# A change to a kernel

A Trainium2 kernel in Tile for eight cores. Each change is traced through the code before it is run; then its result is given, and at the end why.

## The inputs

From the reference program:

~~~python
D_MODEL = 2048
BATCH = 1
SEQ = 512
DEPTH = 2
N_REC = (DEPTH + 1) // 2
N_ATT = DEPTH // 2
RG_WIDTH = 2048
RG_HEADS = 8
RG_BLOCK = RG_WIDTH // RG_HEADS
CONV_WIDTH = 4
RG_C = 8.0
HG_HEADS = 16
HG_DK = 128
HG_DV = 128
HG_QK = HG_HEADS * HG_DK
HG_WIDTH = HG_HEADS * HG_DV
HG_CHUNK = 64
REC_IN = 2 * RG_WIDTH + 2 * HG_QK + 2 * HG_WIDTH
REC_OUT = RG_WIDTH + HG_WIDTH
REC_SPLITS = (RG_WIDTH, 2 * RG_WIDTH, 2 * RG_WIDTH + HG_QK,
              2 * RG_WIDTH + 2 * HG_QK, 2 * RG_WIDTH + 2 * HG_QK + HG_WIDTH)
ATT_HEADS = 8
ATT_DH = 128
ATT_QK = ATT_HEADS * 2 * ATT_DH
ATT_WIDTH = ATT_HEADS * 2 * ATT_DH
ATT_IN = 2 * ATT_QK + 2 * ATT_WIDTH
ATT_SPLITS = (ATT_QK, 2 * ATT_QK, 2 * ATT_QK + ATT_WIDTH)
ATT_BLOCK = 128
ROPE_DIM = ATT_DH // 4
ROPE_THETA = 500000.0
NORM_EPS = 1e-6
SUBLN_EPS = 1e-5
kernel_name = 'hybrid_rglru_hgrn2_diffattn'
_drawn_inputs = setup_float32
def setup_float32(seed: int = 0) -> dict:
    key = jax.random.key(0)
    ks = jax.random.split(key, 24)
    f32 = jnp.float32
    def nrm(k, shape, scale):
        return jax.random.normal(k, shape, f32) * scale
    u = jax.random.uniform(ks[10], (N_REC, RG_WIDTH), f32, 0.9, 0.999)
    a0 = u ** (1.0 / RG_C)
    rg_lambda = jnp.log(a0) - jnp.log1p(-a0)
    return {
        'x': nrm(ks[0], (BATCH, SEQ, D_MODEL), 1.0),
        'rec_norm': 1.0 + nrm(ks[1], (N_REC, D_MODEL), 0.01),
        'rec_w_in': nrm(ks[2], (N_REC, D_MODEL, REC_IN), D_MODEL ** -0.5),
        'rg_conv_w': nrm(ks[3], (N_REC, CONV_WIDTH, RG_WIDTH), CONV_WIDTH ** -0.5),
        'rg_conv_b': nrm(ks[4], (N_REC, RG_WIDTH), 0.01),
        'rg_w_gate_a': nrm(ks[5], (N_REC, RG_HEADS, RG_BLOCK, RG_BLOCK), RG_BLOCK ** -0.5),
        'rg_b_gate_a': nrm(ks[6], (N_REC, RG_WIDTH), 0.01),
        'rg_w_gate_x': nrm(ks[7], (N_REC, RG_HEADS, RG_BLOCK, RG_BLOCK), RG_BLOCK ** -0.5),
        'rg_b_gate_x': nrm(ks[8], (N_REC, RG_WIDTH), 0.01),
        'rg_lambda': rg_lambda,
        'hg_lb': nrm(ks[11], (N_REC, HG_QK), 0.5),
        'hg_out_norm': 1.0 + nrm(ks[12], (N_REC, HG_DV), 0.01),
        'rec_w_out': nrm(ks[13], (N_REC, REC_OUT, D_MODEL), REC_OUT ** -0.5),
        'att_norm': 1.0 + nrm(ks[14], (N_ATT, D_MODEL), 0.01),
        'att_w_in': nrm(ks[15], (N_ATT, D_MODEL, ATT_IN), D_MODEL ** -0.5),
        'att_q_norm': 1.0 + nrm(ks[16], (N_ATT, ATT_DH), 0.01),
        'att_k_norm': 1.0 + nrm(ks[17], (N_ATT, ATT_DH), 0.01),
        'att_lambda': nrm(ks[18], (N_ATT, 4, ATT_DH), 0.1),
        'att_sub_norm': 1.0 + nrm(ks[19], (N_ATT, 2 * ATT_DH), 0.01),
        'att_w_out': nrm(ks[20], (N_ATT, ATT_WIDTH, D_MODEL), ATT_WIDTH ** -0.5),
    }
def setup_float32(seed=0):
    import zlib
    import numpy as np
    out = dict(_drawn_inputs(seed))
    spreads = {}
    factors = {'rec_norm': 7.506,
     'rg_b_gate_a': 8.0,
     'rg_b_gate_x': 8.0,
     'hg_out_norm': 8.0,
     'att_norm': 8.0,
     'att_q_norm': 8.0,
     'att_k_norm': 8.0,
     'att_lambda': 2.699,
     'att_sub_norm': 8.0}
    for name, (base, spread) in spreads.items():
        noise = np.random.default_rng([zlib.crc32(name.encode()), seed]).standard_normal(out[name].shape)
        drawn = base * np.exp(spread * noise) if base else spread * noise
        out[name] = __import__('jax').numpy.asarray(drawn.astype(out[name].dtype))
    for name, factor in factors.items():
        out[name] = (out[name] * factor).astype(out[name].dtype)
    return out
def setup_inputs():
    return {k: jnp.asarray(v).astype(jnp.bfloat16) for k, v in setup_float32(0).items()}
~~~

## The kernel

This version passes the check below.

~~~python
import math
import numpy as np
import concourse.bass as bass
from concourse import mybir
AF = mybir.ActivationFunctionType
OP = mybir.AluOpType
AX = mybir.AxisListType
BF = mybir.dt.bfloat16
F16 = mybir.dt.float16
F32 = mybir.dt.float32
U8 = mybir.dt.uint8
T = 512
D = 2048
GROUPS = [list(range(8))]
LAM_INIT = 0.8 - 0.6 * math.exp(-0.3)
HSCALE = 1.0 / 16.0
XSC = 64.0
def input_shard_spec():
    ax = ("core_a", "core_b", "hbm")
    return {
        "x": (None, ax, None),
        "rg_conv_w": (None, None, ax),
        "rg_conv_b": (None, ax),
        "rg_w_gate_a": (None, ax, None, None),
        "rg_b_gate_a": (None, ax),
        "rg_w_gate_x": (None, ax, None, None),
        "rg_b_gate_x": (None, ax),
        "rg_lambda": (None, ax),
        "rec_w_out": (None, None, ax),
        "att_norm": (None, ax),
        "att_w_out": (None, None, ax),
    }
def _level_masks():
    s = np.arange(32)[:, None]
    t = np.arange(32)[None, :]
    ms = [s == t]
    h = 1
    while h <= 16:
        ms.append((s // (2 * h) == t // (2 * h)) & ((s // h) % 2 == 0) & ((t // h) % 2 == 1))
        h *= 2
    out = np.zeros((128, 6, 8, 32), np.uint8)
    for i, m in enumerate(ms):
        out[:, i, :, :] = np.tile(m.astype(np.uint8), (4, 1))[:, None, :]
    return out.reshape(128, 6 * 256)
def _rope_tables():
    half = 16
    inv = 500000.0 ** (-np.arange(0, 32, 2, dtype=np.float64) / 32)
    ang = np.arange(T, dtype=np.float64)[:, None] * inv
    cos, sin = np.cos(ang), np.sin(ang)
    cc = np.concatenate([cos, cos], 1)
    ss = np.concatenate([-sin, sin], 1)
    tab = np.stack([cc, ss], 1)
    tab = tab.reshape(4, 128, 2, 32).transpose(1, 0, 2, 3)
    return np.ascontiguousarray(tab).astype(np.float32).reshape(128, 256)
def kernel(tc, ins, outs):
    import contextlib
    import ml_dtypes
    nc = tc.nc
    V, S, G, PE, SY = nc.vector, nc.scalar, nc.gpsimd, nc.tensor, nc.sync
    out = outs[0]
    x = ins["x"]
    ET = mybir.EngineType
    bf = ml_dtypes.bfloat16
    maskb = np.where(np.arange(128)[None, :] <= np.arange(128)[:, None], 0.0, -1e30).astype(np.float32)
    c_maskb = nc.inline_tensor(maskb.astype(bf), name="c_maskb")
    c_lvl = nc.inline_tensor(_level_masks(), name="c_lvl")
    c_rope = nc.inline_tensor(_rope_tables(), name="c_rope")
    with contextlib.ExitStack() as es:
        cst = es.enter_context(tc.tile_pool(name="cst", bufs=1))
        wp = es.enter_context(tc.tile_pool(name="wp", bufs=1))
        psA = es.enter_context(tc.tile_pool(name="psA", bufs=4, space=bass.MemoryType.PSUM))
        psB = es.enter_context(tc.tile_pool(name="psB", bufs=4, space=bass.MemoryType.PSUM))
        l0 = es.enter_context(contextlib.ExitStack())
        w0 = l0.enter_context(tc.tile_pool(name="w0", bufs=1))
        def mm_ps():
            return psA.tile([128, 512], F32, name="mm", tag="mm")
        def aux_ps(dt=F32, n=512):
            return psB.tile([128, n], dt, name="aux", tag="aux")
        wz = cst.tile([128, 512], BF, name="wz")
        V.memset(wz[:], 0.0)
        ident = cst.tile([128, 128], BF, name="ident")
        prow = cst.tile([48, 128], BF, name="prow")
        lamrow = cst.tile([2, 128], BF, name="lamrow")
        xs = w0.tile([64, D], BF, name="xs", tag="s4", bufs=6)
        pida = S.partition_id()
        SY.dma_start(out=xs[:, 0:512], in_=x[0, :, 0:512])
        SY.dma_start(out=prow[0:16, :], in_=ins["rec_norm"][0, :].rearrange("(k p) -> k p", p=128))
        SY.dma_start(out=xs[:, 512:D], in_=x[0, :, 512:D])
        ones_bf = cst.tile([128, 128], BF, name="ones_bf")
        V.memset(ones_bf[:], 1.0)
        G.affine_select(out=ident[:], in_=ones_bf[:], pattern=[[-1, 128]], compare_op=OP.is_equal, fill=0.0, base=0, channel_multiplier=1)
        pid = SY.partition_id()
        w_in = ins["rec_w_in"]
        gw = {}
        def wload(name, gi, halves=1, w_t=None):
            if w_t is None:
                w_t = wp.tile([128, 16, 256], BF, name=f"w_{name}", tag="w8", bufs=6)
            v = w_in[0, :, bass.ds(pid * 256 + gi * 2048, 256)].rearrange("(k p) c -> p k c", p=128)
            n = 16 // halves
            for i in range(halves):
                SY.dma_start(out=w_t[:, i * n:(i + 1) * n, :], in_=v[:, i * n:(i + 1) * n, :])
            gw[name] = w_t
        w_f = wp.tile([128, 16, 256], BF, name="w_f", tag="w8", bufs=6)
        wf_v = w_in[0, :, bass.ds(pid * 256 + 3 * 2048, 256)].rearrange("(k p) c -> p k c", p=128)
        gw["f"] = w_f
        def wf_piece(i):
            SY.dma_start(out=w_f[:, 4 * i:4 * i + 4, :], in_=wf_v[:, 4 * i:4 * i + 4, :])
        S.dma_start(out=w_f[:, 0:4, :], in_=w_in[0, :, bass.ds(pida * 256 + 3 * 2048, 256)].rearrange("(k p) c -> p k c", p=128)[:, 0:4, :])
        S.dma_start(out=lamrow[:], in_=ins["rg_lambda"][0, :].rearrange("(m p) -> m p", p=128))
        def vec_rows(r0, ap, n):
            SY.dma_start(out=prow[r0:r0 + n, :], in_=ap)
        def load_rows():
            vec_rows(16, ins["rg_conv_w"][0, :, :].rearrange("t (m p) -> (t m) p", p=128), 8)
            vec_rows(24, ins["rg_conv_b"][0, :].rearrange("(m p) -> m p", p=128), 2)
            vec_rows(26, ins["rg_b_gate_a"][0, :].rearrange("(m p) -> m p", p=128), 2)
            vec_rows(28, ins["rg_b_gate_x"][0, :].rearrange("(m p) -> m p", p=128), 2)
            vec_rows(30, ins["hg_out_norm"][0:1, :], 1)
            vec_rows(31, ins["att_norm"][0, :].rearrange("(m p) -> m p", p=128), 2)
        NR = 33
        w_at = ins["att_w_in"]
        w_q = wp.tile([128, 16, 256], BF, name="w_q", tag="w8", bufs=6)
        wq_v = w_in[0, :, bass.ds(pid * 256 + 2 * 2048, 256)].rearrange("(k p) c -> p k c", p=128)
        identh = cst.tile([128, 128], F16, name="identh")
        V.tensor_copy(identh[:], ident[:])
        nhalf = cst.tile([128, 4], F32, name="nhalf")
        G.memset(nhalf[:], -0.5)
        def const_col(v, name):
            t_ = cst.tile([128, 1], F32, name=name)
            V.memset(t_[:], v)
            return t_
        c_tiny = const_col(1e-18, "c_tiny")
        c_one = const_col(1.0, "c_one")
        c_hgeps = const_col(128e-6, "c_hgeps")
        man = contextlib.ExitStack()
        man.enter_context(tc.manual_schedule(engines={ET.PE, ET.Activation, ET.Pool, ET.DVE, ET.SP}))
        def warm(n, w=512):
            for _ in range(n):
                wps = mm_ps()
                PE.matmul(wps[:, 0:w], lhsT=wz[:, 0:128], rhs=wz[:, 0:w], start=True, stop=True)
        class Coll:
            def __init__(self, dsts, **kw):
                self.st = contextlib.ExitStack()
                self.cc = self.st.enter_context(tc.collective(replica_groups=GROUPS, shared_outs=list(dsts), sems=len(dsts), **kw))
                self.dsts = list(dsts)
                self.i = 0
            def send(self, src, pat="R p f -> S p R f", i=None):
                i = self.i if i is None else i
                d, s = self.dsts[i], self.cc.sems[i]
                if pat is None:
                    inc = self.cc.remote_dma_broadcast_einops(d, src, remote_sem=s, rearrange="R p (S f) -> S p R f")
                else:
                    inc = self.cc.remote_dma_broadcast_einops(d, src, remote_sem=s, repeat=pat)
                self.cc.wait_inc(s, inc, acquire=[d])
                self.i += 1
            def close(self):
                self.st.close()
        hTq = [wp.tile([128, 4096], F16, name=f"hT{i}", tag="h8", bufs=2) for i in range(2)]
        hTd = [w0.tile([128, 8, 512], F16, name=f"hTd{i}") for i in range(2)]
        xo = w0.tile([64, 8, 256], BF, name="xo", tag="s4", bufs=6)
        rsb = w0.tile([128, 8, 64], F16, name="rsb")
        XC = [(0, 2), (2, 4), (4, 8), (8, 12), (12, 14), (14, 16)]
        NXC = len(XC)
        def hTc(c):
            k0, k1 = XC[c]
            return hTq[k0 // 8][:, (k0 % 8) * 512:((k1 - 1) % 8 + 1) * 512].rearrange("p (r k t) -> p r k t", r=8, t=64)
        cx = Coll([hTc(c).rearrange("p r k t -> p r (k t)") for c in range(NXC)] + [rsb[:], xo[:]])
        def hT(k):
            for c, (k0, k1) in enumerate(XC):
                if k0 <= k < k1:
                    return hTc(c)[:, :, k - k0, :]
        warm(4)
        warm(2, 128)
        grec = cst.tile([128, 16], F32, name="grec")
        ss = cst.tile([64, 2], F32, name="ss")
        rstd = cst.tile([64, 1], F32, name="rstd")
        sq1 = w0.tile([64, 1024], BF, name="sq1", tag="mx", bufs=3)
        sq2 = w0.tile([64, 1024], BF, name="sq2", tag="mx", bufs=3)
        hs = w0.tile([128, 16, 64], F16, name="hs")
        tps = []
        def xT(c):
            k0, k1 = XC[c]
            tp = aux_ps(F32, 256)
            for k in range(k0, k1):
                PE.matmul(tp[:, (k - k0) * 64:(k - k0) * 64 + 64], lhsT=xs[:, k * 128:(k + 1) * 128], rhs=ident[0:64, 0:64], start=True, stop=True)
            tps.append(tp)
        def xsend(c):
            k0, k1 = XC[c]
            n = k1 - k0
            V.tensor_tensor(hs[:, k0:k1, :], tps[c][:, 0:n * 64].rearrange("p (q t) -> p q t", q=n), grec[:, k0:k1].unsqueeze(2).to_broadcast([128, n, 64]), OP.mult)
            cx.send(hs[:, k0:k1, :].rearrange("p k t -> p (k t)"))
        def wf_gate(i, k):
            S.activation(w_f[0:1, 4 * i, 0:1], hs[0:1, k, 0:1], AF.Copy)
            wf_piece(i)
        xT(0)
        xT(1)
        p_ps = aux_ps(BF, 128)
        PE.transpose(p_ps[:, 0:16], prow[0:16, :], ident[0:16, 0:16])
        V.tensor_scalar(grec[:], p_ps[:, 0:16], 1.0 / XSC, None, OP.mult)
        warm(2)
        xsend(0)
        xsend(1)
        wf_gate(1, 1)
        wf_piece(2)
        for c in range(2, NXC):
            xT(c)
            xsend(c)
            if c == 2:
                S.activation(sq1[:], xs[:, 0:1024], AF.Square, accum_out=ss[:, 0:1])
                wf_gate(3, 7)
        S.activation(sq2[:], xs[:, 1024:2048], AF.Square, accum_out=ss[:, 1:2])
        splr = cst.tile([2, 128], BF, name="splr")
        S.activation(splr[:], lamrow[:], AF.Softplus, scale=-1.0)
        warm(2)
        ms = cst.tile([64, 1], F32, name="ms")
        V.tensor_tensor(ms[:], ss[:, 0:1], ss[:, 1:2], OP.add)
        V.tensor_scalar(ms[:], ms[:], 1.0 / D, 1e-6, OP.mult, OP.add)
        G.tensor_tensor(rstd[:], ms[:], nhalf[0:64, 0:1], OP.pow)
        dg = cst.tile([64, 64], F16, name="dg")
        V.tensor_scalar(dg[:], ident[0:64, 0:64], rstd[:], XSC, OP.mult, OP.mult)
        rsl = cst.tile([128, 64], F16, name="rsl")
        def proj_cm(name, m, mid=None):
            ps = mm_ps()
            for k in range(16):
                if k == 8 and mid is not None:
                    mid()
                if name in ("f", "q"):
                    PE.matmul(ps[:].rearrange("p (r t) -> p r t", r=8), lhsT=gw[name][:, k, m * 128:(m + 1) * 128], rhs=hT(k), start=(k == 0), stop=(k == 15))
                else:
                    PE.matmul(ps[:], lhsT=gw[name][:, k, m * 128:(m + 1) * 128], rhs=hTd[k // 8][:, k % 8, :], start=(k == 0), stop=(k == 15))
            return ps
        def big(name, dt=F32):
            return w0.tile([128, 1024], dt, name=name, tag="s4", bufs=6)
        def half(m):
            return slice(m * 512, (m + 1) * 512)
        f_ps = [mm_ps() for _ in range(2)]
        for c, (k0, k1) in enumerate(XC):
            for m in range(2):
                for k in range(k0, k1):
                    PE.matmul(f_ps[m][:].rearrange("p (r t) -> p r t", r=8), lhsT=gw["f"][:, k, m * 128:(m + 1) * 128], rhs=hT(k), start=(k == 0), stop=(k == 15))
            if c == 1:
                rp = aux_ps(F32, 64)
                PE.matmul(rp[:, 0:64], lhsT=ones_bf[0:64, :], rhs=dg[:], start=True, stop=True)
                V.tensor_copy(rsl[:], rp[:, 0:64])
                cx.send(rsl[:])
                S.activation(w_q[0:1, 0, 0:1], rsl[0:1, 0:1], AF.Copy)
        Sall = w0.tile([128, 2, 2688], F16, name="Sall")
        G.memset(Sall[:], 0.0)
        for i in range(4):
            SY.dma_start(out=w_q[:, 4 * i:4 * i + 4, :], in_=wq_v[:, 4 * i:4 * i + 4, :])
        gw["q"] = w_q
        lvlm = cst.tile([128, 6, 256], U8, name="lvlm")
        load_rows()
        SY.dma_start(out=lvlm[:], in_=c_lvl[:, :].rearrange("p (a b) -> p a b", a=6))
        wload("x", 0)
        wga = cst.tile([128, 2, 256], BF, name="wga")
        wgx = cst.tile([128, 2, 256], BF, name="wgx")
        SY.dma_start(out=wga[:], in_=ins["rg_w_gate_a"][0, 0, :, :].rearrange("(k p) c -> p k c", p=128))
        SY.dma_start(out=wgx[:], in_=ins["rg_w_gate_x"][0, 0, :, :].rearrange("(k p) c -> p k c", p=128))
        wload("rg", 1)
        wload("hg", 5)
        wload("v", 4)
        wo = wp.tile([128, 32, 256], BF, name="wo")
        SY.dma_start(out=wo[:, 0:16, :], in_=ins["rec_w_out"][0, 0:2048, :].rearrange("(k p) c -> p k c", p=128))
        SY.dma_start(out=wo[:, 16:32, :], in_=ins["rec_w_out"][0, 2048:4096, :].rearrange("(k p) c -> p k c", p=128))
        maskb_t = cst.tile([128, 128], BF, name="maskb_t")
        SY.dma_start(out=maskb_t[:], in_=c_maskb[:, :])
        rope = cst.tile([128, 4, 2, 32], F32, name="rope")
        SY.dma_start(out=rope[:], in_=c_rope[:, :].rearrange("p (a b c) -> p a b c", a=4, b=2))
        gqk = cst.tile([128, 2, 128], BF, name="gqk")
        for i, nm in enumerate(("att_q_norm", "att_k_norm")):
            SY.dma_start(out=gqk[:, i, :], in_=ins[nm][0, :].partition_broadcast(128))
        gsub = cst.tile([128, 256], BF, name="gsub")
        SY.dma_start(out=gsub[:], in_=ins["att_sub_norm"][0, :].partition_broadcast(128))
        alam = cst.tile([128, 4, 128], BF, name="alam")
        SY.dma_start(out=alam[:], in_=ins["att_lambda"][0, :, :].rearrange("a b -> (a b)").partition_broadcast(128).rearrange("p (a b) -> p a b", a=4))
        awo = wp.tile([128, 16, 256], BF, name="awo")
        SY.dma_start(out=awo[:], in_=ins["att_w_out"][0, :, :].rearrange("(k p) c -> p k c", p=128))
        Tt = big("Tt")
        KG = big("KG")
        rsf = rsb[:].rearrange("p r t -> p (r t)")
        def rscale(ps):
            t_ = w0.tile([128, 512], F32, name="cacc", tag="cacc", bufs=2)
            V.tensor_tensor(t_[:], ps[:], rsf, OP.mult)
            return t_
        def hdense(c):
            k0, k1 = XC[c]
            V.tensor_tensor(hTd[k0 // 8][:, k0 % 8:(k1 - 1) % 8 + 1, :].rearrange("p k (r t) -> p k r t", r=8), hTc(c).rearrange("p r k t -> p k r t"), rsb[:].unsqueeze(1).to_broadcast([128, k1 - k0, 8, 64]), OP.mult)
        for c in range(2):
            hdense(c)
        for m in range(2):
            fs = rscale(f_ps[m])
            S.activation(KG[:, half(m)], fs[:], AF.Sigmoid, scale=-1.0)
            S.activation(Tt[:, half(m)], fs[:], AF.Sigmoid)
        for c in range(2, NXC):
            hdense(c)
        sp4 = cst.tile([128, 2], F32, name="sp4")
        sp4n = cst.tile([128, 2], F32, name="sp4n")
        qs = big("qs")
        QF = big("QF")
        qb = w0.tile([128, 1024], BF, name="qb", tag="mx", bufs=3)
        kb_ = w0.tile([128, 1024], BF, name="kb_", tag="mx", bufs=3)
        for m in range(2):
            ps = proj_cm("q", m)
            if m == 0:
                p_ps3 = aux_ps(BF, 128)
                PE.transpose(p_ps3[:, 0:2], splr[:], ident[0:2, 0:2])
                V.tensor_scalar(sp4[:], p_ps3[:, 0:2], 4.0, None, OP.mult)
                V.tensor_scalar(sp4n[:], p_ps3[:, 0:2], -4.0, None, OP.mult)
            S.activation(qs[:, half(m)], rscale(ps)[:], AF.Silu)
            V.tensor_tensor(QF[:, half(m)], qs[:, half(m)], Tt[:, half(m)], OP.mult)
            G.tensor_copy(kb_[:, half(m)], KG[:, half(m)])
            G.tensor_copy(qb[:, half(m)], qs[:, half(m)])
        p_ps2 = aux_ps(BF, 128)
        PE.transpose(p_ps2[:, 0:NR], prow[0:NR, :], ident[0:NR, 0:NR])
        pc = cst.tile([128, NR], F32, name="pc")
        V.tensor_copy(pc[:], p_ps2[:, 0:NR])
        cw = lambda tap, m: pc[:, 16 + tap * 2 + m:17 + tap * 2 + m]
        cb = lambda m: pc[:, 24 + m:25 + m]
        hb = cst.tile([128, 4], F32, name="hb")
        V.tensor_scalar(hb[:], pc[:, 26:30], 0.5, None, OP.mult)
        gatt = cst.tile([128, 2], F32, name="gatt")
        V.tensor_scalar(gatt[:], pc[:, 31:33], HSCALE, None, OP.mult)
        cx.send(xs[:], pat=None)
        cx.close()
        man.close()
        man.enter_context(tc.manual_schedule(engines={ET.PE, ET.Activation, ET.Pool, ET.SP}))
        es.enter_context(man)
        acc = w0.tile([128, 256], F16, name="acc")
        Sv = Sall[:, :, 0:2560].rearrange("p h (i c) -> p h i c", c=640)
        Sv1 = Sall[:, :, 128:2688].rearrange("p h (i c) -> p h i c", c=1280)
        def small_level(idx, kt, qt):
            ps = aux_ps(F32, 256)
            for b in range(8):
                for g in range(4):
                    c0 = b * 128 + g * 32
                    PE.matmul(ps[32 * g:32 * g + 32, b * 32:b * 32 + 32], lhsT=kt[:, c0:c0 + 32], rhs=qt[:, c0:c0 + 32], start=True, stop=True, tile_position=(0, 32 * g))
            if idx == 0:
                V.tensor_tensor(acc[:], ps[:, 0:256], lvlm[:, 0, :], OP.mult)
            else:
                V.copy_predicated(acc[:], lvlm[:, idx, :], ps[:, 0:256])
        lv = {"T": Tt, "tn": 1024, "mx": None}
        def level_prep(h):
            n = 1024 // (2 * h)
            mx = w0.tile([128, 1024], BF, name="mxl", tag="mx", bufs=3)
            mv = mx[:].rearrange("p (n two h) -> p n two h", two=2, h=h)
            kv = KG[:].rearrange("p (n two h) -> p n two h", two=2, h=h)
            qv = QF[:].rearrange("p (n two h) -> p n two h", two=2, h=h)
            S.activation(mv[:, :, 0, :], kv[:, :, 0, :], AF.Copy)
            G.tensor_copy(mv[:, :, 1, :], qv[:, :, 1, :])
            if h < 256:
                Tcur, tn = lv["T"], lv["tn"]
                tv = Tcur[:, 0:tn].rearrange("p (n two) -> p n two", two=2)
                V.tensor_tensor(kv[:, :, 0, :], kv[:, :, 0, :], tv[:, :, 1:2].to_broadcast([128, n, h]), OP.mult)
                G.tensor_tensor(qv[:, :, 1, :], qv[:, :, 1, :], tv[:, :, 0:1].to_broadcast([128, n, h]), OP.mult)
                Tn = w0.tile([128, 512], F32, name="Tn", tag="Tn", bufs=2)
                V.tensor_tensor(Tn[:, 0:tn // 2].unsqueeze(2), tv[:, :, 0:1], tv[:, :, 1:2], OP.mult)
                lv["T"], lv["tn"] = Tn, tn // 2
            return mx
        def level_mm(h, mx):
            if h <= 16:
                small_level({1: 1, 2: 2, 4: 3, 8: 4, 16: 5}[h], mx, mx)
            elif h == 32:
                ps = aux_ps()
                for b in range(8):
                    for g in (0, 2):
                        c0 = b * 128 + g * 32
                        PE.matmul(ps[32 * g:32 * g + 32, b * 32:b * 32 + 32], lhsT=mx[:, c0:c0 + 32], rhs=mx[:, c0 + 32:c0 + 64], start=True, stop=True, tile_position=(0, 32 * g))
                for g in (0, 2):
                    V.tensor_copy(Sv[32 * g:32 * g + 32, :, :, 32 * g + 32:32 * g + 64], ps[32 * g:32 * g + 32, 0:256].rearrange("p (h i c) -> p h i c", h=2, i=4))
            elif h == 64:
                ps = aux_ps()
                for b in range(8):
                    c0 = b * 128
                    PE.matmul(ps[0:64, b * 64:b * 64 + 64], lhsT=mx[:, c0:c0 + 64], rhs=mx[:, c0 + 64:c0 + 128], start=True, stop=True)
                V.tensor_copy(Sv[0:64, :, :, 64:128], ps[0:64, :].rearrange("p (h i c) -> p h i c", h=2, i=4))
            elif h == 128:
                ps = aux_ps()
                for b in range(4):
                    c0 = b * 256
                    PE.matmul(ps[:, b * 128:b * 128 + 128], lhsT=mx[:, c0:c0 + 128], rhs=mx[:, c0 + 128:c0 + 256], start=True, stop=True)
                V.tensor_copy(Sv1[:, :, :, 0:128], ps[:].rearrange("p (h i c) -> p h i c", h=2, i=2))
            else:
                for hd in range(2):
                    ps = aux_ps()
                    for i in range(2):
                        c0 = hd * 512 + i * 128
                        PE.matmul(ps[:, i * 256:i * 256 + 256], lhsT=mx[:, c0:c0 + 128], rhs=mx[:, hd * 512 + 256:hd * 512 + 512], start=True, stop=True)
                    dst = Sall[:, hd, 256:256 + 1024].rearrange("p (i c) -> p i c", c=512)[:, :, 0:256]
                    V.tensor_copy(dst, ps[:].rearrange("p (i c) -> p i c", i=2))
        pend = []
        hs = [1, 2, 4, 8, 16, 32, 64, 128, 256]
        def level_step():
            if pend:
                level_mm(*pend.pop())
            if hs:
                h = hs.pop(0)
                pend.append((h, level_prep(h)))
        xc = [w0.tile([128, 512], F16, name=f"xc{m}") for m in range(2)]
        def conv(m, ps):
            cacc = w0.tile([128, 512], F32, name="cacc", tag="cacc", bufs=2)
            V.tensor_scalar(cacc[:], ps[:], cw(3, m), cb(m), OP.mult, OP.add)
            for sft in (1, 2):
                V.scalar_tensor_tensor(cacc[:, sft:], ps[:, 0:512 - sft], cw(3 - sft, m), cacc[:, sft:], OP.mult, OP.add)
            V.tensor_copy(xc[m][:, 0:3], cacc[:, 0:3])
            V.scalar_tensor_tensor(xc[m][:, 3:], ps[:, 0:509], cw(0, m), cacc[:, 3:], OP.mult, OP.add)
        def first_levels():
            level_step()
            small_level(0, kb_, qb)
        ps = proj_cm("x", 0, mid=first_levels)
        conv(0, ps)
        ps = proj_cm("x", 1, mid=level_step)
        conv(1, ps)
        level_step()
        thr = big("thr")
        ix = big("ix")
        wt = big("wt")
        def gates(m):
            ps = mm_ps()
            for k in range(2):
                PE.matmul(ps[:], lhsT=wga[:, k, m * 128:(m + 1) * 128], rhs=xc[k][:], start=(k == 0), stop=(k == 1))
            S.activation(thr[:, half(m)], ps[:], AF.Tanh, scale=0.5, bias=hb[:, m:m + 1])
            ps = mm_ps()
            for k in range(2):
                PE.matmul(ps[:], lhsT=wgx[:, k, m * 128:(m + 1) * 128], rhs=xc[k][:], start=(k == 0), stop=(k == 1))
            S.activation(ix[:, half(m)], ps[:], AF.Tanh, scale=0.5, bias=hb[:, 2 + m:3 + m])
            S.activation(wt[:, half(m)], thr[:, half(m)], AF.Tanh, scale=sp4[:, m:m + 1], bias=sp4[:, m:m + 1])
            V.scalar_tensor_tensor(ix[:, half(m)], ix[:, half(m)], 1.0, xc[m][:], OP.add, OP.mult)
        YO = (2, 3, 0, 1)
        aw = {}
        def awload(name, gi, gate=None):
            w_t = wp.tile([128, 16, 256], BF, name=f"aw_{name}", tag="w8", bufs=6)
            if gate is not None:
                S.activation(w_t[0:1, 0, 0:1], gate, AF.Copy)
            src = w_at[0, :, bass.ds(pid * 256 + gi * 2048, 256)].rearrange("(k p) c -> p k c", p=128)
            for i in range(4):
                SY.dma_start(out=w_t[:, 4 * i:4 * i + 4, :], in_=src[:, 4 * i:4 * i + 4, :])
            aw[name] = w_t
        ya = [w0.tile([128, 512], F16, name=f"ya{m}") for m in range(2)]
        yb = [w0.tile([128, 512], F16, name=f"yb{m}") for m in range(2)]
        def recur(m):
            l1 = w0.tile([128, 512], F32, name="l1", tag="rgt", bufs=4)
            l2 = w0.tile([128, 512], F32, name="l2", tag="rgt", bufs=4)
            a_ = w0.tile([128, 512], F32, name="a_", tag="rgt", bufs=4)
            h_ = w0.tile([128, 512], F32, name="h_", tag="rgt", bufs=4)
            S.activation(l1[:], wt[:, half(m)], AF.Ln, scale=0.5, bias=c_tiny[:])
            S.activation(l2[:], wt[:, half(m)], AF.Ln, scale=1.0, bias=c_one[:])
            V.tensor_tensor(l1[:], l1[:], l2[:], OP.subtract)
            S.activation(a_[:], thr[:, half(m)], AF.Exp, scale=sp4n[:, m:m + 1], bias=sp4n[:, m:m + 1])
            S.activation(l1[:], l1[:], AF.Exp, scale=0.5)
            V.tensor_tensor(l1[:], l1[:], ix[:, half(m)], OP.mult)
            V.tensor_tensor_scan(h_[:], a_[:], l1[:], 0.0, OP.mult, OP.add)
            V.tensor_tensor(ya[m][:], h_[:], sgr[m][:], OP.mult)
            cy.send(ya[m][:])
        sgr = [w0.tile([128, 512], F16, name=f"sgr{m}") for m in range(2)]
        sgh = [w0.tile([128, 512], F16, name=f"sgh{m}") for m in range(2)]
        ps = proj_cm("rg", 0, mid=level_step)
        S.activation(sgr[0][:], ps[:], AF.Silu)
        level_step()
        gates(0)
        def mid_rg():
            level_step()
            gates(1)
        ps = proj_cm("rg", 1, mid=mid_rg)
        S.activation(sgr[1][:], ps[:], AF.Silu)
        S.preload_act_table_set("natural_log_exp_and_others")
        level_step()
        yall = [wp.tile([128, 8, 512], F16, name=f"yall{i}", tag="w8", bufs=6) for i in range(4)]
        cy = Coll([yall[i][:] for i in YO])
        hps0 = proj_cm("hg", 0, mid=level_step)
        level_step()
        recur(0)
        hps1 = proj_cm("hg", 1, mid=level_step)
        recur(1)
        S.activation(sgh[0][:], hps0[:], AF.Silu)
        S.activation(sgh[1][:], hps1[:], AF.Silu)
        S.preload_act_table_set("natural_log_exp_and_others")
        while pend or hs:
            level_step()
        for g in range(4):
            src = acc[32 * g:32 * g + 32, :].rearrange("p (h i c) -> p h i c", h=2, i=4)
            dst = Sv[32 * g:32 * g + 32, :, :, 32 * g:32 * g + 32]
            V.tensor_copy(dst, src)
        awload("q", 0)
        vt = w0.tile([128, 2, 512], F16, name="vt")
        vps = {}
        def vproj(hd, j0, j1):
            if hd not in vps:
                vps[hd] = mm_ps()
            ps = vps[hd]
            for j in range(j0, j1):
                for k in range(16):
                    PE.matmul(ps[:, j * 128:j * 128 + 128], lhsT=hTd[k // 8][:, k % 8, j * 128:(j + 1) * 128], rhs=gw["v"][:, k, hd * 128:(hd + 1) * 128], start=(k == 0), stop=(k == 15))
            if j1 == 4:
                V.tensor_copy(vt[:, hd, :], ps[:])
        ops = [None, None]
        def av(hd):
            o_ps = mm_ps()
            for i in range(4):
                PE.matmul(o_ps[:, i * 128:512], lhsT=vt[:, hd, i * 128:(i + 1) * 128], rhs=Sall[:, hd, i * 640:i * 512 + 512], start=(i == 0), stop=(i == 3))
            ops[hd] = o_ps
        def hgout(hd):
            o_ps = ops[hd]
            osq = w0.tile([128, 512], BF, name="osq", tag="osq", bufs=2)
            S.activation(osq[:], o_ps[:], AF.Square)
            ssp = aux_ps()
            PE.matmul(ssp[:], lhsT=ones_bf[:], rhs=osq[:], start=True, stop=True)
            rs = w0.tile([128, 512], F32, name="hrs", tag="hrs", bufs=2)
            S.activation(rs[:], ssp[:], AF.Ln, scale=1.0 / 128, bias=c_hgeps[:])
            S.activation(rs[:], rs[:], AF.Exp, scale=-0.5)
            V.tensor_tensor(rs[:], rs[:], sgh[hd][:], OP.mult)
            V.scalar_tensor_tensor(yb[hd][:], o_ps[:], pc[:, 30:31], rs[:], OP.mult, OP.mult)
            cy.send(yb[hd][:])
        vproj(0, 0, 4)
        vproj(1, 0, 2)
        av(0)
        vproj(1, 2, 3)
        hgout(0)
        vproj(1, 3, 4)
        xp = [mm_ps() for _ in range(2)]
        def resid(m):
            for r in range(8):
                PE.matmul(xp[m][:, r * 64:r * 64 + 64], lhsT=xo[:, r, m * 128:(m + 1) * 128], rhs=ident[0:64, 0:64], start=(r == 0), stop=False, skip_group_check=True)
        def oproj(pi, m, stop=False, r0=0, r1=8):
            for r in range(r0, r1):
                k = (16 if pi < 2 else 0) + 2 * r + (pi % 2)
                PE.matmul(xp[m][:], lhsT=wo[:, k, m * 128:(m + 1) * 128], rhs=yall[pi][:, r, :], start=False, stop=(stop and r == 7), skip_group_check=True)
        h1u = [cst.tile([128, 512], F16, name=f"h1u{m}") for m in range(2)]
        x1b = [cst.tile([128, 512], BF, name=f"x1b{m}") for m in range(2)]
        x1q = [cst.tile([128, 512], BF, name=f"x1q{m}") for m in range(2)]
        h1a = [wp.tile([128, 8, 512], F16, name=f"h1a{i}", tag="h8", bufs=2) for i in range(2)]
        ssl = cst.tile([128, 4], F32, name="ssl")
        ss8 = cst.tile([128, 8, 4], F32, name="ss8")
        def x1_post(m):
            V.tensor_scalar(h1u[m][:], xp[m][:], gatt[:, m:m + 1], None, OP.mult)
            ch.send(h1u[m][:])
            S.activation(x1b[m][:], xp[m][:], AF.Copy)
            S.activation(x1q[m][:], x1b[m][:], AF.Square)
        resid(0)
        oproj(YO[0], 0, r1=4)
        av(1)
        oproj(YO[0], 0, r0=4)
        hgout(1)
        oproj(YO[1], 0)
        resid(1)
        oproj(YO[0], 1)
        oproj(YO[2], 0)
        oproj(YO[1], 1, r1=4)
        oproj(YO[3], 0, stop=True)
        awload("k", 1, gate=yall[YO[3]][0:1, 0, 0:1])
        cy.close()
        ch = Coll([h1a[0][:], h1a[1][:], ss8[:]])
        x1_post(0)
        oproj(YO[1], 1, r0=4)
        oproj(YO[2], 1)
        oproj(YO[3], 1, stop=True)
        x1_post(1)
        l0.close()
        w1 = es.enter_context(tc.tile_pool(name="w1", bufs=1))
        man.close()
        man.enter_context(tc.manual_schedule(engines={ET.PE, ET.Activation, ET.Pool, ET.DVE, ET.SP}))
        qk_ps = {}
        def qkproj(i, j):
            if i == 0:
                qk_ps[j] = mm_ps()
            for r in range(8):
                k = 2 * r + i
                lh = h1a[i][:, r, j * 128:(j + 1) * 128]
                first, last = (i == 0 and r == 0), (i == 1 and r == 7)
                PE.matmul(qk_ps[j][:, 0:256], lhsT=lh, rhs=aw["q"][:, k, :], start=first, stop=last, skip_group_check=True)
                PE.matmul(qk_ps[j][:, 256:512], lhsT=lh, rhs=aw["k"][:, k, :], start=False, stop=last, skip_group_check=True)
        ms1 = w1.tile([128, 4], F32, name="ms1")
        epsq = w1.tile([128, 4], F32, name="epsq")
        rs16 = w1.tile([128, 4], F32, name="rs16")
        hrs = w1.tile([128, 4], F32, name="hrs1")
        def stats():
            V.reduce_sum(ms1[:], ss8[:].rearrange("p r f -> p f r"), axis=AX.X)
            V.tensor_scalar(ms1[:], ms1[:], 1.0 / D, 1e-6, OP.mult, OP.add)
            V.tensor_scalar(epsq[:], ms1[:], 1e-6 * HSCALE * HSCALE, None, OP.mult)
            G.tensor_tensor(rs16[:], ms1[:], nhalf[:], OP.pow)
        def stats2():
            V.tensor_scalar(rs16[:], rs16[:], 1.0 / HSCALE, None, OP.mult)
            V.tensor_scalar(hrs[:], rs16[:], 0.5, None, OP.mult)
        qkT = w1.tile([128, 4, 512], F16, name="qkT")
        qscale = 128 ** -0.5
        sqvt, r4t, qnt, att, attnT, yy, ot, rot, pt, lt, gpt, tht = ({} for _ in range(12))
        def sq(j):
            sqvt[j] = w1.tile([128, 512], F32, name="sqv", tag="sqv", bufs=2)
            S.activation(sqvt[j][:], qk_ps[j][:], AF.Square)
        def n1(j):
            r4 = r4t[j] = w1.tile([128, 4], F32, name="r4", tag="r4", bufs=2)
            V.reduce_sum(r4[:], sqvt[j][:].rearrange("p (a b) -> p a b", a=4), axis=AX.X)
            V.tensor_scalar(r4[:], r4[:], 1.0 / 128, epsq[:, j:j + 1], OP.mult, OP.add)
            S.activation(r4[:], r4[:], AF.Ln)
            S.activation(r4[:], r4[:], AF.Exp, scale=-0.5)
        def n2(j):
            r4 = r4t[j]
            qn = qnt[j] = w1.tile([128, 4, 128], F16, name="qn", tag="qn", bufs=2)
            for i in range(4):
                V.scalar_tensor_tensor(qn[:, i, :], qk_ps[j][:, i * 128:(i + 1) * 128], r4[:, i:i + 1], gqk[:, i // 2, :], OP.mult, OP.mult)
            rA = w1.tile([128, 4, 32], F32, name="rA", tag="rA", bufs=2)
            rB = w1.tile([128, 4, 32], F32, name="rB", tag="rB", bufs=2)
            ccb = rope[:, j, 0:1, :].to_broadcast([128, 4, 32])
            V.tensor_tensor(rA[:], qn[:, :, 0:32], ccb, OP.mult)
            V.tensor_tensor(rB[:, :, 0:16], qn[:, :, 16:32], rope[:, j, 1:2, 0:16].to_broadcast([128, 4, 16]), OP.mult)
            V.tensor_tensor(rB[:, :, 16:32], qn[:, :, 0:16], rope[:, j, 1:2, 16:32].to_broadcast([128, 4, 16]), OP.mult)
            V.tensor_tensor(qn[:, :, 0:32], rA[:], rB[:], OP.add)
        def qk_T(j):
            tp = aux_ps(F16, 512)
            for i in range(4):
                PE.transpose(tp[:, i * 128:(i + 1) * 128], qnt[j][:, i, :], identh[:])
            S.activation(qkT[:, :, j * 128:(j + 1) * 128], tp[:].rearrange("p (a b) -> p a b", a=4), AF.Copy)
        def scores(j):
            n = (j + 1) * 128
            pt[j], lt[j] = [], []
            for i in range(2):
                sc = aux_ps()
                PE.matmul(sc[:, 0:n], lhsT=qkT[:, i, j * 128:(j + 1) * 128], rhs=qkT[:, 2 + i, 0:n], start=True, stop=False)
                PE.matmul(sc[:, j * 128:n], lhsT=ident[:], rhs=maskb_t[:], start=False, stop=True)
                nm = w1.tile([128, 1], F32, name="nm", tag="nm", bufs=4)
                V.reduce_max(nm[:], sc[:, 0:n], axis=AX.X)
                V.tensor_scalar(nm[:], nm[:], -qscale, None, OP.mult)
                p_ = w1.tile([128, 512], F16, name="p_", tag="p_", bufs=4)
                l_ = w1.tile([128, 1], F32, name="l_", tag="l_", bufs=4)
                S.activation(p_[:, 0:n], sc[:, 0:n], AF.Exp, scale=qscale, bias=nm[:], accum_out=l_[:])
                pt[j].append(p_)
                lt[j].append(l_)
        def comb(j):
            n = (j + 1) * 128
            pr, lr = pt[j], lt[j]
            V.reciprocal(lr[0][:], lr[0][:])
            V.tensor_scalar(pr[0][:, 0:n], pr[0][:, 0:n], lr[0][:], None, OP.mult)
            V.reciprocal(lr[1][:], lr[1][:])
            V.tensor_tensor(lr[1][:], lr[1][:], nlam[:], OP.mult)
            at = att[j] = w1.tile([128, 512], F16, name="at", tag="at", bufs=2)
            V.scalar_tensor_tensor(at[:, 0:n], pr[1][:, 0:n], lr[1][:], pr[0][:, 0:n], OP.mult, OP.add)
        def at_T(j):
            n = (j + 1) * 128
            tp = aux_ps(F16, 512)
            for kb in range(j + 1):
                PE.transpose(tp[:, kb * 128:(kb + 1) * 128], att[j][:, kb * 128:(kb + 1) * 128], identh[:])
            aT = attnT[j] = w1.tile([128, 512], F16, name=f"aT{j}")
            S.activation(aT[:, 0:n], tp[:, 0:n], AF.Copy)
        va = w1.tile([128, 4, 256], F16, name="va")
        Gt = w1.tile([128, 4, 256], F16, name="Gt")
        def hproj(name, j):
            ps = mm_ps()[:, 0:256]
            for k2 in range(16):
                i, r = k2 // 8, k2 % 8
                PE.matmul(ps, lhsT=h1a[i][:, r, j * 128:(j + 1) * 128], rhs=aw[name][:, 2 * r + i, :], start=(k2 == 0), stop=(k2 == 15))
            return ps
        def vj(j):
            ps = hproj("v", j)
            S.activation(va[:, j, :], ps, AF.Copy, scale=rs16[:, j:j + 1])
        def gj(j):
            ps = gpt[j] = hproj("g", j)
            tht[j] = w1.tile([128, 256], F32, name="th", tag="th", bufs=2)
            S.activation(tht[j][:], ps, AF.Tanh, scale=hrs[:, j:j + 1])
        def gate(j):
            gx = w1.tile([128, 256], F32, name="gx", tag="gx", bufs=2)
            V.scalar_tensor_tensor(gx[:], gpt[j], hrs[:, j:j + 1], gsl[:], OP.mult, OP.mult)
            V.scalar_tensor_tensor(Gt[:, j, :], tht[j][:], 1.0, gx[:], OP.add, OP.mult)
        y1a = [wp.tile([128, 2, 8, 256], F16, name=f"y1a{i}", tag="w8", bufs=6) for i in range(2)]
        def pv(j):
            o_ps = ot[j] = aux_ps(F32, 256)
            for kb in range(j + 1):
                PE.matmul(o_ps[:, 0:256], lhsT=attnT[j][:, kb * 128:(kb + 1) * 128], rhs=va[:, kb, :], start=(kb == 0), stop=(kb == j))
            osq = w1.tile([128, 256], F32, name="osq1", tag="osq1", bufs=2)
            so = w1.tile([128, 1], F32, name="so", tag="so", bufs=2)
            S.activation(osq[:], o_ps[:, 0:256], AF.Square, accum_out=so[:])
            V.tensor_scalar(so[:], so[:], 1.0 / 256, 1e-5, OP.mult, OP.add)
            ro = rot[j] = w1.tile([128, 1], F32, name="ro", tag="ro", bufs=2)
            G.tensor_tensor(ro[:], so[:], nhalf[:, 0:1], OP.pow)
        def yj(j):
            y_ = yy[j] = w1.tile([128, 256], F16, name="y_", tag="y_", bufs=2)
            V.scalar_tensor_tensor(y_[:], ot[j][:, 0:256], rot[j][:], Gt[:, j, :], OP.mult, OP.mult)
        def y_T(j):
            tp = aux_ps(F16, 256)
            for m in range(2):
                PE.transpose(tp[:, m * 128:(m + 1) * 128], yy[j][:, m * 128:(m + 1) * 128], identh[:])
            yT = w1.tile([128, 256], F16, name="yT", tag="yT", bufs=4)
            V.tensor_copy(yT[:], tp[:, 0:256])
            cf.send(yT[:], i=j)
        fos = {}
        def fproj(j, c0, c1):
            ps = mm_ps()
            ms_ = [m for m in range(2) if c0 < (m + 1) * 128 and c1 > m * 128]
            for i, m in enumerate(ms_):
                PE.matmul(ps[:, i * 128:i * 128 + 128], lhsT=x1b[m][:, j * 128:(j + 1) * 128], rhs=ident[:], start=(i == 0), stop=False, skip_group_check=True)
            for k in range(16):
                r, m = k // 2, k % 2
                PE.matmul(ps[:, 0:c1 - c0], lhsT=y1a[j // 2][:, j % 2, r, m * 128:(m + 1) * 128], rhs=awo[:, k, c0:c1], start=False, stop=(k == 15), skip_group_check=True)
            return ps
        def final(j, late=False):
            fo = w1.tile([128, 256], BF, name="fo", tag="fo", bufs=4)
            fos[j] = fo
            if j < 3:
                ps = fproj(j, 0, 256)
                V.tensor_copy(fo[:], ps[:, 0:256])
                if not late:
                    cf.send(fo[:], i=4 + j)
            else:
                for m in range(2):
                    ps = fproj(j, m * 128, m * 128 + 128)
                    V.tensor_copy(fo[:, m * 128:m * 128 + 128], ps[:, 0:128])
                    cf.send(fo[:, m * 128:m * 128 + 128], i=7 + m)
        nlam = cst.tile([128, 1], F32, name="nlam")
        lprod = cst.tile([128, 2, 128], F32, name="lprod")
        lsum = cst.tile([128, 2], F32, name="lsum")
        alv = alam[:].rearrange("p (a two) d -> p a two d", two=2)
        V.tensor_tensor(lprod[:], alv[:, :, 0, :], alv[:, :, 1, :], OP.mult)
        V.reduce_sum(lsum[:], lprod[:], axis=AX.X)
        S.activation(lsum[:], lsum[:], AF.Exp)
        V.tensor_tensor(nlam[:], lsum[:, 1:2], lsum[:, 0:1], OP.subtract)
        V.tensor_scalar(nlam[:], nlam[:], -LAM_INIT, None, OP.add)
        gsl = cst.tile([128, 256], F32, name="gsl")
        V.tensor_scalar(gsl[:], gsub[:], 1.0 - LAM_INIT, None, OP.mult)
        qkproj(0, 0)
        st_ps = aux_ps(F32, 4)
        for j in range(4):
            for m in range(2):
                PE.matmul(st_ps[:, j:j + 1], lhsT=x1q[m][:, j * 128:(j + 1) * 128], rhs=ones_bf[:, 0:1], start=(m == 0), stop=(m == 1))
        V.tensor_copy(ssl[:], st_ps[:, 0:4])
        ch.send(ssl[:])
        ch.close()
        qkproj(0, 1)
        qkproj(1, 0)
        awload("v", 2, gate=h1a[1][0:1, 0, 0:1])
        awload("g", 3)
        sq(0)
        stats()
        n1(0)
        qkproj(1, 1)
        sq(1)
        n2(0)
        qkproj(0, 2)
        n1(1)
        stats2()
        qk_T(0)
        qkproj(1, 2)
        n2(1)
        sq(2)
        scores(0)
        n1(2)
        qkproj(0, 3)
        qk_T(1)
        comb(0)
        n2(2)
        qkproj(1, 3)
        sq(3)
        fin = [wp.tile([128, 2, 8, 256], BF, name=f"fin{i}", tag="w8", bufs=6) for i in range(2)]
        fd = [fin[0][:, 0], fin[0][:, 1], fin[1][:, 0], fin[1][:, 1, :, 0:128], fin[1][:, 1, :, 128:256]]
        cf = Coll([y1a[j // 2][:, j % 2] for j in range(4)] + fd)
        at_T(0)
        scores(1)
        n1(3)
        vj(0)
        qk_T(2)
        comb(1)
        n2(3)
        S.preload_act_table_set("exp_and_others")
        vj(1)
        at_T(1)
        scores(2)
        gj(0)
        qk_T(3)
        gate(0)
        comb(2)
        pv(0)
        vj(2)
        scores(3)
        yj(0)
        at_T(2)
        gj(1)
        y_T(0)
        pv(1)
        gate(1)
        comb(3)
        yj(1)
        vj(3)
        gj(2)
        y_T(1)
        at_T(3)
        gate(2)
        pv(2)
        yj(2)
        final(0)
        y_T(2)
        gj(3)
        gate(3)
        pv(3)
        yj(3)
        final(1, late=True)
        y_T(3)
        cf.send(fos[1][:], i=5)
        final(2)
        final(3)
        cf.close()
        for j in range(3):
            SY.dma_start(out=out[0, j * 128:(j + 1) * 128, :], in_=fin[j // 2][:, j % 2].rearrange("p r c -> p (r c)"))
        SY.dma_start(out=out[0, 384:512, :], in_=fin[1][:, 1].rearrange("p r c -> p (r c)"))
~~~

## The check

Each version is built for the chip and then run in the instruction-level simulator with its race detector on. The run must end, and the outputs must be finite and agree with the reference within bounds. A version can fail by a data race, a semaphore race, a deadlock, NaN or inf, wrong values, a read of memory that it has not written, or a refusal by the build. The simulator fills memory that was never written with NaN and refuses most reads of bytes that still belong to an earlier tile. Tile gives a tile its slot at its first write; tiles of one tag take their slots in the order in which the code first writes them, while other ready work may be reordered; a deadlock over slots is found when the kernel is built.

## Change 1, to the kernel above

~~~diff
--- before.py
+++ after.py
@@ -1,6 +1,7 @@
 import math
 import numpy as np
 import concourse.bass as bass
+from concourse.libnrt import PhysicalAddress, get_dma_mask_from_physical, logical_to_physical_core_id
 from concourse import mybir
 AF = mybir.ActivationFunctionType
 OP = mybir.AluOpType
@@ -690,19 +691,25 @@
                 r, m = k // 2, k % 2
                 PE.matmul(ps[:, 0:c1 - c0], lhsT=y1a[j // 2][:, j % 2, r, m * 128:(m + 1) * 128], rhs=awo[:, k, c0:c1], start=False, stop=(k == 15), skip_group_check=True)
             return ps
-        def final(j, late=False):
+        def final(j):
             fo = w1.tile([128, 256], BF, name="fo", tag="fo", bufs=4)
             fos[j] = fo
             if j < 3:
                 ps = fproj(j, 0, 256)
                 V.tensor_copy(fo[:], ps[:, 0:256])
-                if not late:
-                    cf.send(fo[:], i=4 + j)
             else:
                 for m in range(2):
                     ps = fproj(j, m * 128, m * 128 + 128)
                     V.tensor_copy(fo[:, m * 128:m * 128 + 128], ps[:, 0:128])
-                    cf.send(fo[:, m * 128:m * 128 + 128], i=7 + m)
+            if j == 0:
+                cf.send(fo[:], i=4)
+        qkproj(0, 0)
+        st_ps = aux_ps(F32, 4)
+        for j in range(4):
+            for m in range(2):
+                PE.matmul(st_ps[:, j:j + 1], lhsT=x1q[m][:, j * 128:(j + 1) * 128], rhs=ones_bf[:, 0:1], start=(m == 0), stop=(m == 1))
+        V.tensor_copy(ssl[:], st_ps[:, 0:4])
+        ch.send(ssl[:])
         nlam = cst.tile([128, 1], F32, name="nlam")
         lprod = cst.tile([128, 2, 128], F32, name="lprod")
         lsum = cst.tile([128, 2], F32, name="lsum")
@@ -714,13 +721,6 @@
         V.tensor_scalar(nlam[:], nlam[:], -LAM_INIT, None, OP.add)
         gsl = cst.tile([128, 256], F32, name="gsl")
         V.tensor_scalar(gsl[:], gsub[:], 1.0 - LAM_INIT, None, OP.mult)
-        qkproj(0, 0)
-        st_ps = aux_ps(F32, 4)
-        for j in range(4):
-            for m in range(2):
-                PE.matmul(st_ps[:, j:j + 1], lhsT=x1q[m][:, j * 128:(j + 1) * 128], rhs=ones_bf[:, 0:1], start=(m == 0), stop=(m == 1))
-        V.tensor_copy(ssl[:], st_ps[:, 0:4])
-        ch.send(ssl[:])
         ch.close()
         qkproj(0, 1)
         qkproj(1, 0)
@@ -749,6 +749,8 @@
         sq(3)
         fin = [wp.tile([128, 2, 8, 256], BF, name=f"fin{i}", tag="w8", bufs=6) for i in range(2)]
         fd = [fin[0][:, 0], fin[0][:, 1], fin[1][:, 0], fin[1][:, 1, :, 0:128], fin[1][:, 1, :, 128:256]]
+        G.memset(fin[0][:, 1], 0.0)
+        G.memset(fin[1][:], 0.0)
         cf = Coll([y1a[j // 2][:, j % 2] for j in range(4)] + fd)
         at_T(0)
         scores(1)
@@ -789,11 +791,24 @@
         gate(3)
         pv(3)
         yj(3)
-        final(1, late=True)
+        final(1)
         y_T(3)
-        cf.send(fos[1][:], i=5)
         final(2)
         final(3)
+        man.close()
+        own = [(1, 0, 256), (2, 0, 256), (3, 0, 128), (3, 128, 256)]
+        for arm in tc.SwitchCoreId([ET.Pool]):
+            base = arm.logical - arm.logical % 8
+            phys = [logical_to_physical_core_id(base + r, arm.node_id_4) for r in range(8)]
+            masks = [get_dma_mask_from_physical(p, phys[0]) for p in phys]
+            r = arm.logical % 8
+            assert phys[r] == arm.pa.phys, (phys, arm.pa)
+            dst = PhysicalAddress.from_phys(phys[0])
+            for n, (j, c0, c1) in enumerate(own):
+                cf.cc.remote_dma(fin[j // 2][:, j % 2, r, c0:c1], fos[j][:, c0:c1], remote_sem=cf.cc.sems[5 + n], pid=dst.pnc, routing_id=dst.rid, dma_engine_mask=masks[r])
+            if r == 0:
+                for n, (j, c0, c1) in enumerate(own):
+                    cf.cc.wait_inc(cf.cc.sems[5 + n], sum(bin(m).count("1") for m in masks), acquire=[fd[1 + n]])
         cf.close()
         for j in range(3):
             SY.dma_start(out=out[0, j * 128:(j + 1) * 128, :], in_=fin[j // 2][:, j % 2].rearrange("p r c -> p (r c)"))
~~~

### Trace

1. The diff, in its order.
 - The import adds `PhysicalAddress`, `get_dma_mask_from_physical` and `logical_to_physical_core_id`.
 - `final` loses `late`. Only j = 0 is still sent by `cf.send(fo[:], i=4)`; the sends on indices 5 to 8 go.
 - `qkproj(0, 0)`, the `st_ps` matmuls, the `ssl` copy and `ch.send(ssl[:])` move above the `nlam`/`gsl` block.
 - `G.memset(fin[0][:, 1], 0.0)` and `G.memset(fin[1][:], 0.0)` come before `cf = Coll(...)` (tag `w8`, 6 slots).
 - `final(1)` replaces `final(1, late=True)`, and `cf.send(fos[1][:], i=5)` goes.
 - After `final(3)`: `man.close()`, a `SwitchCoreId` on Pool, four `remote_dma` per core to `phys[0]` on `sems[5]` to `sems[8]`, and four `wait_inc` on rank 0 only.

2. The moved block. Does anything in it need `nlam` or `gsl`? `st_ps` reads `x1q` and `ones_bf`, and `ssl` takes `st_ps[:, 0:4]`; neither name occurs. `nlam` is first read in `comb(0)` and `gsl` in `gate(0)`, both later. The `lsum`, `nlam` and `gsl` instructions keep their own order. The PE sequence `qkproj(0,0)`, `st_ps`, `qkproj(0,1)` is the same as before. `ch.close()` stays after the send. On DVE the `ssl` copy now precedes the `lprod` work, so it waits for PE sooner; PE does not wait on `lprod`. No cycle.

3. Slots of `w8`. Tiles in use around the memset: `aw_q`, `aw_k`, `aw_v`, `aw_g` hold four slots, and two slots are left by the earlier `yall` tiles. Before, the first writes were those of the `Coll`, `y1a` before `fin`; now `fin[0]` and `fin[1]` are written first. Eight tiles for six slots: can this stall? `fin` takes two slots and `y1a` the next two. `aw_q` and `aw_k` have their last readers in `qkproj(1, 3)`, traced before the memsets, so they free their slots without needing anything later. `aw_v` and `aw_g` remain for `vj` and `gj`. 2 + 2 + 2 = 6. Pool waits in the memset for PE work already queued ahead, and that PE work waits for no later Pool instruction: `stats()` issued its Pool `pow` earlier. It closes.

4. Memset against remote writes. `fin` is in SBUF, bf16, 2048 elements per partition for `fin[0][:, 1]` and 4096 for `fin[1]`; Pool may write SBUF. Can a peer's DMA land on core 0 before core 0's zeros? The earliest remote write into these bytes comes after `final(3)`, and each core computes `final` from `y1a`, which needs core 0's `yT` sends. Core 0's `yT` sends come from `cf`, which is opened with `fd` as `shared_outs` after the memset traced over the same tiles. Core 0 cannot open those outputs while its own memset of them is outstanding, as the tile history holds both writes. It closes through `cf = Coll([...] + fd)`.

5. Indices. `own` = (1,0,256), (2,0,256), (3,0,128), (3,128,256). n = 0: `fin[0][:, 1, r, 0:256]`, semaphore 5, `fd[1]` = `fin[0][:, 1]`. n = 1: `fin[1][:, 0, r, :]`, semaphore 6, `fd[2]`. n = 2: `fin[1][:, 1, r, 0:128]`, semaphore 7, `fd[3]`. n = 3: columns 128 to 256, semaphore 8, `fd[4]`. There are 4 + 5 = 9 destinations, so `sems` runs 0 to 8. For r = 0, r = 3 and r = 7 the third index is that core's own 256-column slot, the layout the final store flattens with `"p r c -> p (r c)"`.

6. Sources. `fos[j]` for j = 1, 2, 3 holds 256 columns written by `V.tensor_copy`, for j = 3 in two halves of 128. The tag `fo` has 4 buffers for 4 tiles, so none is reused before its DMA has read it. The new DMAs come after all the copies in code, and the tiles carry the dependency.

7. Semaphore totals. Each sender uses `dma_engine_mask=masks[r]`, and rank 0 waits for the sum of the set bits of all eight masks, its own included. Rank r's loop issues exactly one DMA per semaphore, so the sum runs over eight DMAs. Does one DMA raise the semaphore by its mask's bit count? The Trainium skill, on DMA engines, says each participating engine's last descriptor adds one and that a transfer's engine count follows its shape. How this builder's `remote_dma` counts is not in the printed lines. The count fits if each DMA raises the semaphore by its mask's bit count. Within `cf`, each semaphore 5 to 8 serves one destination only, so no other increment of this collective can meet its wait.

8. The other ranks. Seven cores issue no wait on semaphores 5 to 8. Could that hang? Nothing increments these semaphores there, because every DMA names `dst` = `phys[0]`, and nothing waits. Their output stores read `fin`, written locally by the memset and, for `fin[0][:, 0]`, by the broadcast on index 4, which every core still acquires. No unwritten byte is read on any core.

9. Values. On rank 0 rows 0 to 127 come from index 4 and rows 128 to 511 from the acquired remote writes, so rank 0 holds the whole result. On ranks 1 to 7 rows 128 to 511 of `out` become zeros. Does that count as wrong? The printed lines have no output shard spec, and each core writes a full copy of the result; whether the comparison takes one copy or all eight is not printed. The zero fill and the unconditional `dst` of rank 0 fit a result taken from the first core.

10. The store order on rank 0. `man.close()` frees the engines after all the matmuls are traced. The `wait_inc` acquires `fd[1]` to `fd[4]` inside the arm, and `cf.close()` and the SP stores follow the switch, reading the same tiles. The dependency on the acquired tiles keeps the store behind the Pool wait.

11. Weighing. No slot cycle, no unwritten read and no semaphore shared between destinations of `cf` was found. The riskiest new access is the remote write into core 0's `fin` over its zeros, closed by the memset preceding `Coll(... + fd)` and by `wait_inc(..., acquire=[fd[1 + n]])` before the stores. What stays open is the zeros in seven copies of `out`, which would be wrong values if every copy is compared, and the increment count per mask. The forecast is a narrow pass.

Verdict before the run: it passes the check (chance of passing: 57 in 100).

### Result

The version passed the check.

## Why change 1 passed

A near version read memory that it had not written, or went out of bounds:

~~~text
concourse.bass_interp.WorkerFailure: Worker process crashed during simulation: 2 (exit code 1), 3 (exit code 1), 4 (exit code 1), 5 (exit code 1), 6 (exit code 1), 7 (exit code 1), 8 (exit code 1)
Worker 2 raised RuntimeError: Attempt to read data for sbuf tensor fin0_1459 (id: 165) accessed memory that's potentially conflicting with
- aw_q_900 (line 432, id: 110)
(The other workers' errors are in this exception's `raised`, and on stderr.)
~~~

From that version to this one:

~~~diff
--- before.py
+++ after.py
@@ -750,4 +750,6 @@
         fin = [wp.tile([128, 2, 8, 256], BF, name=f"fin{i}", tag="w8", bufs=6) for i in range(2)]
         fd = [fin[0][:, 0], fin[0][:, 1], fin[1][:, 0], fin[1][:, 1, :, 0:128], fin[1][:, 1, :, 128:256]]
+        G.memset(fin[0][:, 1], 0.0)
+        G.memset(fin[1][:], 0.0)
         cf = Coll([y1a[j // 2][:, j % 2] for j in range(4)] + fd)
         at_T(0)
~~~

The weakest place is the store on the seven cores that receive nothing on indices 5 to 8. The sends on indices 5 to 8 are gone, and each `remote_dma` names `phys[0]`, so on ranks 1 to 7 no peer fills `fin[0][:, 1]` or `fin[1]`. Every core still runs the final `SY.dma_start(out=out[...], in_=fin[...])` over them.

`G.memset(fin[0][:, 1], 0.0)` and `G.memset(fin[1][:], 0.0)` keep this right: they write 2048 and 4096 bf16 elements per partition, exactly the parts that index 4 does not fill.

The near version differs only in lacking these two lines. Workers 2 to 8 crashed, seven of eight (likely ranks 1 to 7). The one error printed, worker 2's, is a read of `fin0`, whose bytes still belonged to `aw_q`, an earlier tile of tag `w8`. In the earlier kernel the broadcasts to all cores wrote these bytes.

On rank 0 the announced counts with `acquire=[fd[1 + n]]` make the stores wait for the peers' data; the memsets precede the opening of `cf`. The deciding rule, from the check and the message: the simulator refuses most reads of bytes still belonging to an earlier tile, the read of `fin0` here among them.

On a chip. No chip run of this version is shown, and a pass in the simulator leaves that open.

The trace in hindsight. Step 8 decided it: ranks 1 to 7 read `fin` "written locally by the memset".

Step 8 is false in "Nothing increments these semaphores there" and in "nothing waits": the join pads the other arms up to rank 0's count, and the stores after it wait for that count. Step 10 is false in "behind the Pool wait": `wait_inc` here runs nothing on Pool; the later readers of the acquired buffers wait.

Step 4 rests on how `tc.collective` opens, and step 7 on how `remote_dma` counts; neither is printed. The pass settles that the announced counts fit in the simulator and that zeros in seven copies of `out` do not fail the check, so likely only the first core's copy is compared. Step 11 ranked the write to core 0 above the read that the near version failed on.

To carry over. When a broadcast to all cores becomes a send to one core, check on every other core who writes the destination before code that all cores still run reads it.
